# A change to a kernel

A Trainium2 kernel in raw Bass. Each change is traced through the code before it is run; then its result is given, and at the end why.

## The inputs

From the reference program:

~~~python
D_MODEL = 1024
BATCH = 1
SEQ = 1024
DEPTH = 2
N_META = 16
N_A_LAYERS = DEPTH // 2
N_B_LAYERS = DEPTH - N_A_LAYERS
POOL_WINDOWS = (2, 4, 8, 16)
N_POOL_GROUPS = len(POOL_WINDOWS)
POOL_GROUP_DIM = D_MODEL // N_POOL_GROUPS
HEAD_DIM = 64
N_Q_HEADS = D_MODEL // HEAD_DIM
N_KV_HEADS = max(1, N_Q_HEADS // 8)
GROUP = N_Q_HEADS // N_KV_HEADS
ATTN_DIM = N_Q_HEADS * HEAD_DIM
KV_DIM = N_KV_HEADS * HEAD_DIM
WINDOW = 128
BLOCK = 128
N_BUCKETS = 32
MAX_DISTANCE = 128
D_FF = (((8 * D_MODEL + 2) // 3 + 255) // 256) * 256
EPS = 1e-6
PAD_FRONT = (-N_META) % BLOCK
DEPTH_2 = 1
D_MIX = D_MODEL
D_A = D_MIX // 2
D_B = D_MIX - D_A
HEAD_A = 64
G_A = D_A // HEAD_A
HEAD_B = 64
H_B = D_B // HEAD_B
CHUNK = 128
DECAY_RANK = 64
ICLR_RANK = 64
LN_EPS = 1e-5
GN_EPS = 64e-5
ALPHA = (2 * DEPTH_2) ** 0.25
BETA = (8 * DEPTH_2) ** -0.25
N_COLS_A = 3 * D_A
N_COLS_B = 4 * D_B + DECAY_RANK + ICLR_RANK
N_COLS = N_COLS_A + N_COLS_B
_drawn_inputs = setup_inputs
def setup_inputs(seed=0):
    out = dict(first_inputs(seed))
    for name, value in second_inputs(seed + 1).items():
        if name != "x":
            out[name + "_2"] = value
    return out
def setup_inputs(seed=0):
    import zlib
    import numpy as np
    out = dict(_drawn_inputs(seed))
    spreads = {}
    factors = {'b_k': 24.984,
     'b_q': 3.522,
     'sinks': 8.0,
     'ln_v_g_2': 6.254,
     'ln_v_b_2': 28.554,
     'w_up_2': 4.854,
     'k_k_2': 25.876,
     'gn_g_2': 8.0,
     'gn_b_2': 42.921,
     'ln_b_2': 2.858,
     'b_spatial_2': 3.606}
    for name, (base, spread) in spreads.items():
        noise = np.random.default_rng([zlib.crc32(name.encode()), seed]).standard_normal(out[name].shape)
        drawn = base * np.exp(spread * noise) if base else spread * noise
        out[name] = __import__('jax').numpy.asarray(drawn.astype(out[name].dtype))
    for name, factor in factors.items():
        out[name] = (out[name] * factor).astype(out[name].dtype)
    return out
~~~

## The kernel

This version passes the check below. Parts that the changes do not touch are left out, as marked.

~~~python
import concourse.bass as bass
from concourse import mybir
from contextlib import ExitStack, contextmanager
from itertools import count, groupby
f32 = mybir.dt.float32
f32r = mybir.dt.float32r
ALU = mybir.AluOpType
ACT = mybir.ActivationFunctionType
P = 128
D = 1024
KC = D // P
SEQ = 1024
META = 16
NT = SEQ // P
TOK = META + SEQ
# ... lines 16 to 22 left out
PAD = P - META
NEG = -1e30
TILES_META = [(0, META)] + [(META + P * i, P) for i in range(NT)]
TILES_SEQ = [(P * i, P) for i in range(NT)]
SLICES_META = [(0, 348), (348, 346), (694, 346)]
# ... lines 28 to 79 left out
    same = (s // CHUNK) == (t // CHUNK)
# ... lines 81 to 123 left out
class Builder:
    def __init__(self, nc, ctx, ins, out):
        self.nc, self.ctx, self.ins, self.out = nc, ctx, ins, out
        self.eps = self.sb(ctx, "eps", [P, 1])
        self.ident = self.sb(ctx, "identity", [P, P])
        self.scopes = []
        self.first = self.sb(ctx, "first_weights", [P, 512])
# ... lines 131 to 134 left out
        self.Y = self.sb(ctx, "Y", [P, NT + 1, D])
# ... lines 136 to 141 left out
        first = self.first[:, :].rearrange("p (k f) -> p k f", f=P)
        return [first[:, 2 * i:2 * i + 2] for i in range(2)]
    def sb(self, ctx, name, shape, dt=f32, side="left"):
        return ctx.enter_context(self.nc.sbuf_tensor(name, shape, dt, side=side))
    def ps(self, ctx, name, shape, dt=f32):
# ... lines 147 to 167 left out
    def alloc_x(self, ctx, name, tokens, side="left"):
# ... lines 169 to 180 left out
def pool_stage(b, fetch, residual, store, post_gain, pre_gain, bias):
# ... lines 182 to 186 left out
    with b.stage() as ctx:
# ... lines 188 to 204 left out
        tp = b.ps(ctx, "pool_tp", [P, KC, P])
# ... lines 206 to 212 left out
        def cols(t):
# ... lines 214 to 220 left out
        with nc.Block() as block:
            @block.sync
            def _(sp):
# ... lines 224 to 228 left out
                def keep(t):
                    sp.wait_ge(s["x"], t + 1)
                    sp.dma_start(store[cols(t), :], b.Y[0:rows(t), t]).then_inc(s["stored"], 16)
# ... lines 232 to 241 left out
                sp.dma_start(b.ident[:, :], ins["cst"][:, C_ID:C_ID + P]).then_inc(s["gains"], 16)
# ... lines 243 to 266 left out
            def _(act):
                act.wait_ge(s["eps"], 1)
                def square(t, src, row, total, root):
# ... lines 270 to 272 left out
                    act.activation(st[0:r, row + 1, t:t + 1], st[0:r, row, t:t + 1], ACT.Sqrt, bias=b.eps[0:r], scale=1.0 / D).then_inc(s[root], 1)
# ... lines 274 to 278 left out
                for k in range(N + 5):
# ... lines 280 to 297 left out
                    if 0 <= t < N:
                        act.wait_ge(s["tp"], t + 1)
                        act.activation(b.XH[:, :, cols(t)], turned(t)[:, :, 0:rows(t)], ACT.Copy).then_inc(s["xh"], 1)
# ... lines 301 to 303 left out
            def _(dve):
# ... lines 305 to 307 left out
                def low(t):
                    if 0 <= t < N:
                        dve.wait_ge(s["xh"], t + 1)
                        dve.tensor_tensor(b.XL[:, :, cols(t)], turned(t)[:, :, 0:rows(t)], b.XH[:, :, cols(t)].bitcast(f32), ALU.subtract).then_inc(s["xl"], 1)
                inverted(0)
                inverted(1)
                for k in range(N + 5):
# ... lines 315 to 328 left out
                    if 0 <= t < N:
# ... lines 330 to 333 left out
                        if t >= 2:
                            dve.wait_ge(s["tp"], t - 1)
# ... lines 336 to 353 left out
            def _(pe):
# ... lines 355 to 360 left out
                for k in range(N + 4):
# ... lines 362 to 382 left out
                    if 0 <= t < N:
# ... lines 384 to 396 left out
                        last.then_inc(s["tp"], 1)
# ... lines 398 to 413 left out
class Tail:
    STEPS = 5
    def __init__(self, b, ctx, name, tiles, residual, store, post_gain, pre_gain=None, modulate=None, cols=None,
                 ready=None, junk=None, tp=None, sole=False, loads=2, slots=2, lag_2=2, lag_h=3, lag_l=None):
        self.b, self.tiles, self.residual, self.store = b, tiles, residual, store
# ... lines 419 to 421 left out
        self.cols = cols or (lambda t: slice(tiles[t][0], tiles[t][0] + tiles[t][1]))
        self.ready = ready or (lambda eng, t: None)
# ... lines 424 to 432 left out
        self.tp = tp if tp is not None else b.ps(ctx, name + "tp", [P, slots, KC, P])
# ... lines 434 to 465 left out
        s, Y, xn = self.s, self.b.Y, self.xn
# ... lines 467 to 477 left out
    def _square(self, act, t, row, total, root):
# ... lines 479 to 481 left out
        act.activation(st[0:r, row + 1, t:t + 1], st[0:r, row, t:t + 1], ACT.Sqrt, bias=self.b.eps[0:r], scale=1.0 / D).then_inc(self.s[root], 1)
    def scalar(self, act, k):
# ... lines 484 to 487 left out
        if 0 <= k - lag < self.N and not self.modulate:
# ... lines 489 to 491 left out
            if self.gpre is None:
                r = self.tiles[t][1]
                act.wait_ge(s["r2"], t + 1)
                if t >= 2:
                    act.wait_ge(s["tp"], t - 1)
                act.activation(self.xn[0:r, t % 2], self.b.Y[0:r, t], ACT.Copy, scale=self.st[0:r, 5, t:t + 1]).then_inc(s["xn"], 1)
        if 0 <= k - self.lag_h < self.N:
            t = k - self.lag_h
            for i, f in enumerate(self._halves(t)):
                act.wait_ge(s["tp"], t + i + 1)
                act.activation(self.b.XH[:, f, self.cols(t)], self.tp[:, t % self.slots, f, 0:self.tiles[t][1]], ACT.Copy).then_inc(s["xh"], 1)
    def vector(self, dve, k):
        s, st, Y, xn = self.s, self.st, self.b.Y, self.xn
# ... lines 505 to 527 left out
    def _low(self, dve, t):
        if 0 <= t < self.N:
            r, o = self.tiles[t][1], self.cols(t)
            for i, f in enumerate(self._halves(t)):
                dve.wait_ge(self.s["xh"], t + i + 1)
                dve.tensor_tensor(self.b.XL[:, f, o], self.tp[:, t % self.slots, f, 0:r], self.b.XH[:, f, o].bitcast(f32), ALU.subtract).then_inc(self.s["xl"], 1)
    def _second(self, dve, t):
        s, st, Y, xn = self.s, self.st, self.b.Y, self.xn
# ... lines 536 to 538 left out
        if self.modulate:
            dve.wait_ge(s["x"], t + 1)
            if t >= 2:
                dve.wait_ge(s["tp"], t - 1)
            dve.tensor_tensor(xn[0:r, t % 2], Y[0:r, t], self.scale[0:r], ALU.mult).then_inc(s["r2"], 1)
        else:
            dve.wait_ge(s["sd2"], t + 1)
            dve.reciprocal(st[0:r, 5, t:t + 1], st[0:r, 4, t:t + 1]).then_inc(s["r2"], 1)
            if self.gpre is not None:
                dve.wait_ge(s["r2"], t + 1)
                if t >= 2:
                    dve.wait_ge(s["tp"], t - 1)
# ... lines 551 to 553 left out
    def tensor(self, pe, t):
# ... lines 555 to 558 left out
        for half in self._halves(t):
            for f in range(half.start, half.stop):
                last = pe.transpose(self.tp[:, t % self.slots, f, 0:r], self.xn[0:r, t % 2, f * P:(f + 1) * P], self.b.ident[0:r, 0:r])
            last.then_inc(self.s["tp"], 1)
def ffn_stage(b, fetch, name, layer, tiles, slices, tail_lag, make_tail):
    nc, ins = b.nc, b.ins
    NS, NTL = len(slices), len(tiles)
# ... lines 566 to 570 left out
    wdn = ins["w_down"][layer]
    with b.stage() as ctx:
        rawd = b.sb(ctx, name + "rawd", [P, D])
        dH = b.sb(ctx, name + "dH", [P, 2, D], f32r)
        dL = b.sb(ctx, name + "dL", [P, 2, D], f32r)
        hH = b.sb(ctx, name + "hH", [P, 2, 2, TOK], f32r)
        hL = b.sb(ctx, name + "hL", [P, 2, 2, TOK], f32r)
        dn = b.ps(ctx, name + "dn", [P, 4, 512])
        w0H = b.sb(ctx, name + "w0H", [P, 2, KC, P], f32r)
        w0L = b.sb(ctx, name + "w0L", [P, 2, KC, P], f32r)
        with ExitStack() as early:
            w1H = b.sb(early, name + "w1H", [P, 2, KC, P], f32r)
            w1L = b.sb(early, name + "w1L", [P, 2, KC, P], f32r)
            raw = b.sb(early, name + "raw", [P, 2, KC, P])
            sg = b.sb(early, name + "sg", [P, 2, WMAX])
            hf = b.sb(early, name + "hf", [P, 2, WMAX])
            gu = b.ps(early, name + "gu", [P, 2, 2, 512])
# ... lines 588 to 594 left out
        def gate_src(q):
            return wgu[:, bass.ds(q, 1)].rearrange("p c k f -> p (c k) f")
        def up_src(q):
            return wgu[:, bass.ds(NQ + q, 1)].rearrange("p c k f -> p (c k) f")
        def down_src(q):
            return wdn[bass.ds(q * P, P), :]
        with nc.Block() as block:
# ... lines 602 to 688 left out
            def _(dve):
                def split_gate_up(q, slot, first=False):
                    if first:
                        for i in range(PIECES):
                            k = slice(2 * i, 2 * i + 2)
# ... lines 694 to 817 left out
QUARTER = 4 * P
def strassen_ffn(b, fetch, name, layer, off, NS, make_tail):
    nc, ins = b.nc, b.ins
    half = 512 + off // 2
# ... lines 822 to 826 left out
    wdn = ins["w_down"][layer]
    h_out = nc.dram_tensor(name + "hidden", [P, NQ, 2 * half], f32, kind="Internal").ap()
    fetched = 16 * b.fetched
    FIRST_TILE = 1 if off else 0
    with b.stage() as ctx:
        ps = b.ps(ctx, name + "ps", [P, 8, 512])
        with ExitStack() as early:
            with ExitStack() as plain:
                rawE_plain = b.sb(plain, name + "rawE_plain", [P, 8, QUARTER])
            lowE = b.sb(early, name + "lowE", [P, 8, QUARTER], f32r)
# ... lines 837 to 843 stand in the diff
        with ExitStack() as plain:
            ring_plain = b.sb(plain, name + "ring_plain", [P, R, 4, 512])
        ring = b.sb(ctx, name + "ring", [P, R, 4, 512], f32r)
        KB = b.sb(ctx, name + "kb", [P, HQ, 512])
        strips = b.sb(ctx, name + "strips", [P, 512]) if off else None
        Y = b.Y[:, :, :].rearrange("p t d -> p (t d)")
        rawO = Y[:, 0:8 * QUARTER].rearrange("p (s f) -> p s f", f=QUARTER)
        lowO = b.Y_rounded[:, 0:8 * QUARTER].rearrange("p (s f) -> p s f", f=QUARTER)
        highO = b.Y_rounded[:, 8 * QUARTER:15 * QUARTER].rearrange("p (s f) -> p s f", f=QUARTER)
# ... lines 853 to 858 stand in the diff
        s = {n: b.sem(ctx, name + n) for n in ("r0", "chi", "clo", "cls", "sv", "sh", "sl", "t", "hi", "lo", "prod", "cp", "c", "g1", "g2", "h", "chain",
                                               "ad", "h2", "l2", "pd", "ev", "acc", "last", "meta", "strips", "msum", "mout")}
        s_md = [b.sem(ctx, f"{name}md{p}") for p in range(2)]
        s_w = [[b.sem(ctx, f"{name}w{n}{p}") for n in "abc"] for p in range(2)]
        s_st = [[b.sem(ctx, f"{name}st{h}{p}") for h in range(2)] for p in range(2)]
        s_ld = [b.sem(ctx, f"{name}ld{r}") for r in range(R)]
        bank_a, bank_b = ((0, 1, 7, 2), (3, 4, 5, 6)) if off else ((4, 5, 6, 7), (0, 1, 2, 3))
        META_BANK = 6
        tp = ps[:, bank_b[0]:bank_b[0] + 4].rearrange("p (s c) (f t) -> p s (c f) t", s=2, t=P)
# ... lines 868 to 875 left out
        tail = make_tail(ctx, out_ready, tp)
        def group(g):
            return ps[:, NS * g:NS * (g + 1), 0:W]
# ... lines 879 to 892 left out
        PIECES_LO = (slice(0, 2), slice(2, 5, 2), slice(5, 7), slice(7, 8))
        PIECES_HI = (slice(0, 2), slice(2, 4), slice(4, 6), slice(6, 7))
        def src(q, upper, k):
            return wgu[:, bass.ds((NQ if upper else 0) + q, 1), QUARTER * k:QUARTER * (k + 1)].rearrange("p c f -> p (c f)")
        def src_both(q):
            return wgu[:, bass.ds(NQ + q, 1)].rearrange("p c (k f) -> p (c k) f", f=QUARTER)
        def hidden(q, i):
            return h_out[:, bass.ds(q, 1), half * i:half * (i + 1)].rearrange("p c t -> p (c t)")
        def hidden_tiles(q, i):
            return h_out[:, q, off + 512 * i:off + 512 * (i + 1)]
        def down(q, f):
            return wdn[P * q:P * (q + 1), 512 * f:512 * (f + 1)]
# ... lines 905 to 940 left out
        def sources(n):
            p, j = steps[n]
            both = [(slice(0, 2), ring_plain[:, n % R, 0:2])]
            if p in ("P5", "P6"):
                return [(slice(0, 1), KS[:, j:j + 1]), (slice(1, 2), KB[:, j:j + 1])]
            if p == "P1" and j >= R:
                return [(slice(0, 1), ring_plain[:, n % R, 0:1]), (slice(1, 2), KB[:, j:j + 1])]
# ... lines 948 to 961 left out
        with nc.Block() as block:
            @block.sync
            def _(sp):
                def fetch_a(q, par):
                    sp.dma_start(raw[par][:, 0], src(q, False, 0)).then_inc(s_w[par][0], 16)
                def fetch_b(q, par):
                    sp.dma_start(raw[par][:, 3:5], src_both(q)).then_inc(s_w[par][1], 16)
# ... lines 969 to 975 stand in the diff
                def body(i, par, m, first=False, more=True):
                    if more:
                        sp.wait_ge(s["prod"], 7 * i + 1)
                        fetch_a(i + 4, par)
                    if off and par == 0:
                        sp.wait_ge(s["meta"], m + 2)
# ... lines 982 to 991 left out
                for k in range(2):
                    sp.dma_start(raw[0][:, 6, 2 * P * k:2 * P * (k + 1)], wgu[:, 0, QUARTER + 2 * P * k:QUARTER + 2 * P * (k + 1)]).then_inc(s_w[0][2] if k else s["r0"], 16)
# ... lines 994 to 997 left out
                if off:
# ... lines 999 to 1035 left out
                if off:
# ... lines 1037 to 1060 left out
            def _(act):
# ... lines 1062 to 1081 left out
                def classical_silu(q):
                    for i in range(2):
# ... lines 1084 to 1086 left out
                        act.activation(tm[:, 0, 3 * i], group(CLASSICAL[q][i]), ACT.Silu).then_inc(s["g1"], 1)
                def sum_high(n, at):
                    act.wait_ge(s["sv"], at)
                    act.activation(sx[:, n, 0], sx_plain[:, n, 1], ACT.Copy).then_inc(s["sh"], 1)
                def body(i, par, first=0, more=True):
# ... lines 1092 to 1096 left out
                    act.activation(tm[:, par, 0], group(a_group(par)), ACT.Copy).then_inc(s["cp"], 1)
# ... lines 1098 to 1101 left out
                    act.activation(tm[:, par, 2], group(C_GROUP), ACT.Copy).then_inc(s["cp"], 1)
# ... lines 1103 to 1106 left out
                    if off:
                        act.wait_ge(s["meta"], half_of(i, par) + 2)
                    act.activation(tm[:, par, 1], group(a_group(par)), ACT.Copy).then_inc(s["cp"], 1)
# ... lines 1110 to 1113 left out
                    act.activation(tm[:, par, 0], tm[:, par, 0], ACT.Silu).then_inc(s["g1"], 1)
                    act.wait_ge(s["prod"], 7 * i + 7)
                    act.activation(tm[:, par, 3], group(a_group(par)), ACT.Silu).then_inc(s["g2"], 1)
# ... lines 1117 to 1135 left out
                act.activation(quarter(b.XH, 0, 1), tm[:, 1].rearrange("p a n w -> p a (n w)"), ACT.Copy).then_inc(s["sh"], 1)
# ... lines 1137 to 1151 left out
                def copies(first, banks, half_rows, feature, wait_tail=False):
                    for t in range(4):
                        act.wait_ge(s["pd"], 4 * first + t + 1)
                        act.activation(b.Y[:, FIRST_TILE + 4 * half_rows + t, 512 * feature:512 * (feature + 1)], ps[:, banks[t]], ACT.Copy).then_inc(s["ev"], 1)
# ... lines 1156 to 1158 left out
                done = {HQ + AHEAD: (HQ - 1, bank_a, 0, 0), 2 * HQ + AHEAD: (2 * HQ - 1, bank_b, 1, 1), 3 * HQ + AHEAD: (3 * HQ - 1, bank_a, 0, 1)}
                tails = 0
                for n in range(R - 1, len(steps)):
                    if n in done:
                        copies(*done[n])
                    if off and n == 2 * R:
                        act.wait_ge(s["meta"], N // 2 + 2)
                        for x in range(4):
                            act.activation(strips[32 * x:32 * x + META], ps[32 * x:32 * x + META, META_BANK], ACT.Copy).then_inc(s["strips"], 1)
                        for x in range(2):
                            act.wait_ge(s["msum"], x + 1)
                            act.activation(b.Y[0:META, 0, 512 * x:512 * (x + 1)], ps[0:META, bank_b[x]], ACT.Copy).then_inc(s["mout"], 1)
                    if n >= P4_FIRST + R - FIRST_TILE and tails < EARLY:
                        tail.scalar(act, tails)
                        tails += 1
                    step_high(n)
                for t in range(4):
                    act.wait_ge(s["pd"], 4 * OUTER + t + 1)
                    act.activation(b.Y[:, FIRST_TILE + 4 + t, 0:512], ps[:, bank_a[t]], ACT.Copy).then_inc(s["last"], 1)
                    tail.scalar(act, tails + t)
                for k in range(tails + 4, tail.N + tail.STEPS):
                    tail.scalar(act, k)
            @block.vector
            def _(dve):
                def classical_low():
                    for k in range(2):
                        f = slice(2 * P * k, 2 * P * (k + 1))
                        dve.wait_ge(s["chi"], k + 1)
                        dve.tensor_tensor(low[0][:, 0, f], b.first[:, f], high[0][:, 0, f].bitcast(f32), ALU.subtract).then_inc(s["clo"], 1)
                    for k in range(2):
                        f = slice(2 * P * k, 2 * P * (k + 1))
# ... lines 1190 to 1198 left out
                def classical_hidden(q):
                    for i in range(2):
                        dve.wait_ge(s["g1"], 2 * q + i + 1)
                        dve.wait_ge(s["cls"], 4 * q + 3 + i)
                        if q:
                            dve.wait_ge(s_st[0][i], 16 * q)
                            if off:
                                dve.wait_ge(s["meta"], 1)
                        dve.tensor_tensor(tm[:, 0, 1 + i], tm[:, 0, 3 * i], group(CLASSICAL[q][2 + i]), ALU.mult).then_inc(s["h"], 1)
                s2 = tm[:, 1].rearrange("p a n w -> p a (n w)")
# ... lines 1209 to 1211 left out
                def combine(out, x, y, op, at):
                    dve.wait_ge(s["sv"], at)
# ... lines 1214 to 1236 left out
                def at(m, par):
                    return (16 * (m + 1) if par == 0 else 16 * (m + 2), 16 * (m + 2), 16 * (m + 2))
                def body(i, par, m, wait=True, more=True):
                    o = 1 - par
                    if more:
                        made_sums(o, i + 1, wait, *at(m + par, o))
# ... lines 1243 to 1246 left out
                    dve.tensor_tensor(tm[:, par, 1], tm[:, par, 1], group(C_GROUP), ALU.add).then_inc(s["c"], 1)
# ... lines 1248 to 1250 left out
                    dve.tensor_tensor(tm[:, par, 2], tm[:, par, 2], group(a_group(par)), ALU.add).then_inc(s["c"], 1)
# ... lines 1252 to 1254 left out
                    dve.tensor_tensor(tm[:, par, 0], tm[:, par, 0], group(C_GROUP), ALU.add).then_inc(s["c"], 1)
                    dve.wait_ge(s["g1"], 4 + i + 1)
                    dve.tensor_tensor(tm[:, par, 1], tm[:, par, 1], tm[:, par, 0], ALU.mult).then_inc(s["h"], 1)
                    dve.wait_ge(s["g2"], i + 1)
                    dve.tensor_tensor(tm[:, par, 2], tm[:, par, 2], tm[:, par, 3], ALU.mult).then_inc(s["h"], 1)
# ... lines 1260 to 1272 left out
                made_sums(0, 0, False, *at(0, 0))
# ... lines 1274 to 1297 left out
                def add_out(first, banks, half_rows, feature, ev):
                    for t in range(4):
# ... lines 1300 to 1302 left out
                        dve.tensor_tensor(y, y, ps[:, banks[t]], ALU.add).then_inc(s["acc"], 1)
                done = {4 * HQ + AHEAD: (4 * HQ - 1, bank_b, 0, 1, 8), 5 * HQ + AHEAD: (5 * HQ - 1, bank_a, 1, 1, 4), 6 * HQ + AHEAD: (6 * HQ - 1, bank_b, 0, 0, 0)}
# ... lines 1305 to 1315 left out
            def _(pe):
                def matmul3(o, wh, wl, xh, xl, first, last):
                    pe.matmul(o, wh, xh, start=first, stop=False, skip_group_check=True)
                    pe.matmul(o, wh, xl, start=False, stop=False, skip_group_check=True)
                    return pe.matmul(o, wl, xh, start=False, stop=last, skip_group_check=True)
                def classical_part(q, upper, i, ks):
                    for k in ks:
                        at_raw, at_high = ((0, 0), (6, 5), (3, 1), (4, 3))[2 * upper + k // 4]
                        f = slice(P * (k % 4), P * (k % 4 + 1))
                        for n in range(NS):
                            t = slice(half * i + W * n, half * i + W * (n + 1))
                            o = ps[:, NS * CLASSICAL[q][2 * upper + i] + n, 0:W]
                            mm = matmul3(o, high[q][:, at_high, f], low[q][:, at_raw, f], b.XH[:, k, t], b.XL[:, k, t], k == 0, k == KC - 1)
                    if ks[-1] == KC - 1:
                        mm.then_inc(s["cls"], 1)
# ... lines 1331 to 1337 stand in the diff
                        pe.wait_ge(s["clo"], k // 2 + 1)
                        for i in range(2):
                            classical_part(0, 0, i, (k, k + 1))
                    pe.wait_ge(s["clo"], 5)
                    classical_part(0, 1, 0, range(KC))
                    pe.wait_ge(s["g1"], 1)
                    classical_part(0, 1, 1, range(KC))
                def classical_second():
# ... lines 1346 to 1350 left out
                    if off:
                        pe.wait_ge(s_md[0], 16)
# ... lines 1353 to 1358 left out
                def meta_pair(m):
                    pe.wait_ge(s["h"], 4 * m + 7)
                    pe.wait_ge(s_md[0], 16 * (m + 2))
                    pe.wait_ge(s_md[1], 16 * (m + 2))
                    meta_down(0, 0, False)
                    meta_down(1, 2, False).then_inc(s["meta"], 1)
                def product(p, par, g, fresh):
                    xh, xl = operand(p)
                    for n in range(NS):
                        t = slice(W * n, W * (n + 1))
                        for k in range(4):
                            f = slice(P * k, P * (k + 1))
                            last = matmul3(ps[:, NS * g + n, 0:W], high[par][:, p, f], low[par][:, RAW[p], f], xh[:, k, t], xl[:, k, t], fresh and k == 0, k == 3)
                    last.then_inc(s["prod"], 1)
                def body(i, par, m, first=0):
# ... lines 1374 to 1386 left out
                    if off and first == 1:
                        pe.wait_ge(s["h"], 3)
                        pe.wait_ge(s_md[1], 16)
                        meta_down(0, 2, True).then_inc(s["meta"], 1)
                    elif off and par == 0:
# ... lines 1392 to 1407 left out
                def tile(n, t, bank, fresh, last):
                    r = n % R
                    f = slice(P * t, P * (t + 1))
                    ah, al = ring[:, r, 2, f], ring[:, r, 0, f]
                    bh, bl = ring[:, r, 3], ring[:, r, 1]
                    o = ps[:, bank]
                    pe.matmul(o, ah, bh, start=fresh, stop=False, skip_group_check=True)
                    pe.matmul(o, ah, bl, start=False, stop=False, skip_group_check=True)
                    return pe.matmul(o, al, bh, start=False, stop=last, skip_group_check=True)
                def emptied(p, t):
# ... lines 1418 to 1420 left out
                    if p == "P1" and off:
                        pe.wait_ge(s["c"], 3 * N)
                    if p == "P5":
                        pe.wait_ge(s["g2"], N)
                        if off:
# ... lines 1426 to 1435 left out
                for n in range(OUTER):
                    p, j = steps[n]
                    pe.wait_ge(s["l2"], split_at[n + 1])
                    for t in range(4):
                        if j == 0:
                            emptied(p, t)
                        bank = (bank_b if p in ("P5", "P3", "P2") else bank_a)[t]
                        tile(n, t, bank, j == 0 and p in ("P1", "P5", "P2"), j == HQ - 1).then_inc(s["pd"], 1)
                    if off and n == 1:
                        meta_pair(N // 2 - 1)
                    if off and n == R:
                        for x in range(2):
                            for y in range(2):
                                at = slice(32 * x + 64 * y, 32 * x + 64 * y + META)
                                if y == 0:
                                    pe.wait_ge(s["strips"], 4)
                                mm = pe.matmul(ps[0:META, bank_b[x]], b.ident[at, at], strips[at], start=(y == 0), stop=(y == 1))
                            mm.then_inc(s["msum"], 1)
                    if n >= OUTER - 3 - FIRST_TILE:
                        tail.tensor(pe, n - (OUTER - 3 - FIRST_TILE))
                pe.wait_ge(s["l2"], split_at[-1])
                for t in range(4):
                    for n in range(OUTER, len(steps)):
                        mm = tile(n, t, bank_a[t], False, n == len(steps) - 1)
                    mm.then_inc(s["pd"], 1)
                    if t == 2:
                        tail.tensor(pe, EARLY - 1)
                for t in range(EARLY, tail.N):
# ... lines 1464 to 1478 left out
def project_features(b, fetch, name, chunks, small, evac_act, evac_dve=None, raws=3, guests=(), banks=4, within=False):
    M = len(chunks)
    units = [(m, n, c0, w) for m in range(M) for n, (c0, w) in enumerate(chunks[m][1])]
    of = [[u for u in range(len(units)) if units[u][0] == m] for m in range(M)]
# ... lines 1483 to 1485 left out
    def ready(m):
# ... lines 1487 to 1489 left out
    def pair(i):
        return slice(2 * i, 2 * i + 2)
    with b.stage(within) as ctx:
# ... lines 1493 to 1495 left out
        pr = b.ps(ctx, name + "pr", [P, banks, 512])
# ... lines 1497 to 1507 left out
        with b.nc.Block() as block:
            @block.sync
            def _(sp):
# ... lines 1511 to 1514 left out
                for m in range(M):
                    if m >= raws:
                        sp.wait_ge(s["lo"], ready(m - raws))
# ... lines 1518 to 1563 left out
            def _(dve):
# ... lines 1565 to 1579 left out
                def split(m):
                    dve.wait_ge(s["hi"], ready(m))
# ... lines 1582 to 1601 left out
            def _(pe):
                done = s["dve"] if evac_dve else s["act"]
                for m in range(M):
                    for guest in guests:
                        guest.tensor(pe, m)
                    if m:
                        pe.wait_ge(s["lo"], ready(m))
# ... lines 1609 to 1625 left out
def project_tokens(b, fetch, name, weights, parts, small, evac, on_act=False, slots=2, raws=3, make_tail=None, order=None, side=None):
    order = order or list(range(parts))
    LAG = 3
    with b.stage() as ctx:
# ... lines 1630 to 1632 left out
        pr = b.ps(ctx, name + "pr", [P, 4, 512])
# ... lines 1634 to 1829 left out
        Y = b.Y[:, :, :].rearrange("p t d -> p (t d)")
# ... lines 1831 to 1873 left out
                dve.tensor_scalar(self.w[0][0:1, 512 * c:512 * (c + 1)], self.pm[:, c % 2], 1.0 if c // 2 == 1 else 0.0, None, ALU.add).then_inc(s["row"], 1)
# ... lines 1875 to 1921 left out
def attention_stage(b, KT, V, QT, bias_rows, sinks):
# ... lines 1923 to 1925 left out
    with b.stage() as ctx:
# ... lines 1927 to 1931 left out
        tp = b.ps(ctx, "attn_tp", [P, 2, 4, P])
        op = b.ps(ctx, "op", [P, 2, 512])
        s = {n: b.sem(ctx, "attn_" + n) for n in ("qk", "max", "nm", "dm", "exp", "es", "den", "rd", "pn", "tp", "pT", "pv", "xh", "xl", "mask")}
# ... lines 1935 to 1939 left out
        with nc.Block() as block:
            @block.tensor
            def _(pe):
                for k in range(LAST):
# ... lines 1944 to 1954 left out
                    if 3 <= k < U + 3:
# ... lines 1956 to 1962 left out
                        last.then_inc(s["tp"], 1)
# ... lines 1964 to 2017 left out
            def _(act):
                for k in range(1, LAST):
                    if k < U + 1:
# ... lines 2021 to 2023 left out
                        if u >= 4:
                            act.wait_ge(s["tp"], u - 3)
# ... lines 2026 to 2030 left out
                    if 3 <= k < U + 3:
                        u = k - 3
                        act.wait_ge(s["tp"], u + 1)
                        if u >= 2:
                            act.wait_ge(s["pv"], u - 1)
                        act.activation(pT[:, u % 2], tp[:, u % 2], ACT.Copy).then_inc(s["pT"], 1)
# ... lines 2037 to 2043 left out
def layer1_mixer(b, residual_out, x1, ada_rows, bias_table):
    ins = b.ins
    with b.stage() as ctx:
# ... lines 2047 to 2051 left out
        with b.stage() as c2:
# ... lines 2053 to 2068 left out
            def evac(act, m, n, c0, w, bank, _, u):
                cols = slice(P + c0, P + c0 + w) if c0 < SEQ else slice(PAD, P)
                if m == 0:
                    act.activation(KT[0:HD, 0, cols], bank[0:HD], ACT.Identity, bias=bk[0:HD]).then_inc(kvg.kv, 1)
                    act.activation(KT[HD:P, 1, cols], bank[HD:P], ACT.Identity, bias=bk[HD:P]).then_inc(kvg.kv, 1)
                    act.wait_ge(kvg.kv, 2 * n + 2)
                    return None
                if m == 1:
                    act.activation(VT[:, cols], bank, ACT.Identity, bias=bv[:, :]).then_inc(kvg.kv, 1)
# ... lines 2078 to 2129 left out
        row = lambda x, i: x[:, i].rearrange("p (g o) -> p g o", o=1).broadcast_to([P, NT * GA, HD])
        tiles = lambda x: x[:, :].rearrange("p (o f) -> p o f", o=1).broadcast_to([P, NT, DA])
# ... lines 2132 to 2174 left out
class GateGuest(Guest):
# ... lines 2176 to 2188 left out
        self.cols = b.sb(ctx, "gate_cols", [P, 5, 4])
# ... lines 2190 to 2213 left out
    def sync(self, sp, m):
        ins, s = self.b.ins, self.s
        if m == 1:
# ... lines 2217 to 2219 left out
            for i, n in enumerate(("a0_2", "k_k_2", "k_a_2", "r_k_2")):
                sp.dma_start(self.cols[:, i], ins[n]).then_inc(s["in"], 16)
# ... lines 2222 to 2241 left out
    def scalar_step(self, act, m):
        s, gp, cols = self.s, self.gp, self.cols
# ... lines 2244 to 2246 left out
        if 2 <= m < 6:
# ... lines 2248 to 2251 left out
            for h in range(2):
                act.activation(self.a[:, c, 512 * h:512 * (h + 1)], gp[:, 2 * h + 1], ACT.Sigmoid, bias=cols[:, 0, c:c + 1]).then_inc(s["rate"], 1)
# ... lines 2254 to 2263 left out
        if 3 <= m < 7:
# ... lines 2265 to 2269 left out
            act.activation(self.PB[:, 12 + c], self.PB[:, 4 + c], ACT.Copy, scale=cols[:, 1, c:c + 1]).then_inc(s["raw"], 1)
# ... lines 2271 to 2283 left out
    def vector(self, dve, m):
        s, gp, cols, PB = self.s, self.gp, self.cols, self.PB
        if m == 2:
            dve.wait_ge(s["in"], 176)
            dve.tensor_scalar(cols[:, 4], cols[:, 2], -1.0, 1.0, ALU.mult, ALU.add).then_inc(s["cols"], 1)
# ... lines 2289 to 2299 left out
        if 3 <= m < 7:
            c = m - 3
            dve.wait_ge(s["cols"], 1)
# ... lines 2303 to 2306 left out
            dve.scalar_tensor_tensor(self.part, self.a[:, c], cols[:, 2, c:c + 1], PB[:, 4 + c], ALU.mult, ALU.mult).then_inc(s["part"], 1)
            dve.wait_ge(s["raw"], c + 1)
            dve.wait_ge(s["part"], c + 1)
            dve.scalar_tensor_tensor(PB[:, 4 + c], PB[:, 4 + c], cols[:, 4, c:c + 1], self.part, ALU.mult, ALU.add).then_inc(s["key"], 1)
# ... lines 2311 to 2325 left out
        if 9 <= m < 13:
# ... lines 2327 to 2333 left out
            dve.scalar_tensor_tensor(self.staged[c % 2], PB[:, c], cols[:, 3, c:c + 1], PB[:, 4 + c], ALU.mult, ALU.mult).then_inc(s["rk"], 1)
# ... lines 2335 to 2417 left out
def recurrence_stage(b, PB, kk, ab, lw, tris, later):
# ... lines 2419 to 2423 left out
    with b.stage() as ctx:
# ... lines 2425 to 2440 left out
        S = b.sb(ctx, "S", [P, 4, H])
# ... lines 2442 to 2469 left out
        def at(e, q):
# ... lines 2471 to 2493 left out
        with nc.Block() as block:
# ... lines 2495 to 2695 left out
            def _(pe):
# ... lines 2697 to 2808 left out
                def chain(t, n):
# ... lines 2810 to 2821 left out
                    elif n in ("sa0", "sa1"):
# ... lines 2823 to 2827 left out
                        for c in range(4):
                            for e in range(2):
                                mm = pe.matmul(ch[at(e, q), head(e, c)], WT[rows(e), q, c], S[rows(e), c], start=True, stop=True)
                    elif n in ("st0", "st1"):
                        dd.wait(pe, t, f"sa{q}1")
                        for c in range(4):
                            for i, right in ((2, T[:, t % 3, 3]), (1, SA)):
                                for e in range(2):
                                    mm = pe.matmul(ch[rows(e), H * c:H * (c + 1)], T[at(e, q), t % 3, i, head(e, c)], right[at(e, q), head(e, c)], start=(i == 2), stop=(i == 1))
                    else:
                        da.wait(pe, t, "rk")
                        dd.wait(pe, t, "sx1" if q else "sa01")
                        for c in range(4):
                            for i, left in ((0, SA), (1, T[:, t % 3, 3])):
                                for e in range(2):
                                    mm = pe.matmul(yp[rows(e), P * c + H * q:P * c + H * (q + 1)], left[at(e, q), head(e, c)], RBK[at(e, q), t % 3, i, head(e, c)],
                                                   start=False, stop=(i == 1), skip_group_check=True)
# ... lines 2845 to 2888 left out
def recurrent_output(b, PB, bv, later, joined, gates):
    nc, ins = b.nc, b.ins
    y, gated = PB[:, 0:4], PB[:, 12:16]
    with b.stage() as ctx:
# ... lines 2893 to 2895 left out
        cols = b.sb(ctx, "gn_cols", [P, 2, 4])
        sq = b.sb(ctx, "gn_sq", [P, 8, 512])
        sd = b.sb(ctx, "gn_sd", [8, 2, 2, 512])
        pp = b.ps(ctx, "gn_ps", [P, 4, 512])
# ... lines 2900 to 2906 left out
        def sl(i):
            return i % 4, slice(512 * (i // 4), 512 * (i // 4 + 1))
        with nc.Block() as block:
            @block.sync
            def _(sp):
                sp.dma_start(ind[:, :, :], ins["cst"][:, C_IND:C_BACK].rearrange("p (f h) -> p f h", h=8)).then_inc(s["in"], 16)
                sp.dma_start(back[:, :, :], ins["cst"][0:8, C_BACK:C_TRIX64].rearrange("h (f p) -> h f p", p=P)).then_inc(s["in"], 16)
                sp.dma_start(cols[:, 0], ins["gn_g_2"]).then_inc(s["in"], 16)
                sp.dma_start(cols[:, 1], ins["gn_b_2"]).then_inc(s["in"], 16)
# ... lines 2916 to 2940 left out
            def _(act):
# ... lines 2942 to 2949 left out
                for i in range(8):
                    c, t = sl(i)
                    act.wait_ge(s["dve"], i + 1)
                    act.activation(y[:, c, t], y[:, c, t], ACT.Identity, bias=cols[:, 1, c:c + 1], scale=cols[:, 0, c:c + 1]).then_inc(s["aff"], 1)
# ... lines 2954 to 2971 left out
def join_stage(b, PB, a):
    nc = b.nc
    gate = PB[:, 12:16]
    with b.stage() as ctx:
        tp = b.ps(ctx, "join_tp", [P, 2, 4, P])
        s_tp, s_h, s_l, s_gh, s_gl = (b.sem(ctx, "join_" + n) for n in ("tp", "h", "l", "gh", "gl"))
        with nc.Block() as block:
            @block.tensor
            def _(pe):
                for t in range(NT):
                    if t >= 2:
                        pe.wait_ge(s_l, t - 1)
                    for c in range(4):
                        mm = pe.transpose(tp[:, t % 2, c], a[:, t, P * c:P * (c + 1)], b.ident[:, :])
                    mm.then_inc(s_tp, 1)
            @block.scalar
            def _(act):
                for t in range(NT):
# ... lines 2990 to 2993 left out
                    act.activation(b.XH[:, 0:4, P * t:P * (t + 1)], tp[:, t % 2], ACT.Copy).then_inc(s_h, 1)
            @block.vector
            def _(dve):
                for t in range(NT):
# ... lines 2998 to 3002 left out
                    o = (slice(None), slice(0, 4), slice(P * t, P * (t + 1)))
                    dve.tensor_tensor(b.XL[o], tp[:, t % 2], b.XH[o].bitcast(f32), ALU.subtract).then_inc(s_l, 1)
class FinalTail:
# ... lines 3006 to 3008 left out
    def __init__(self, b, ctx, x, out, ready):
        self.b, self.x, self.out, self.ready = b, x, out, ready
        self.rx = b.sb(ctx, "fin_x", [P, self.XS, 512])
        self.z = b.sb(ctx, "fin_z", [P, 2, D])
        self.g = b.sb(ctx, "fin_g", [P, D])
        self.be = b.sb(ctx, "fin_b", [P, D])
# ... lines 3015 to 3019 left out
        self.pieces = [(t, slice(0, D)) for t in range(NT - 1)] + [(NT - 1, slice(512 * h, 512 * (h + 1))) for h in range(2)]
# ... lines 3021 to 3023 left out
    def sync(self, sp):
        s, N = self.s, len(self.pieces)
        for u in range(2 * NT + 5):
# ... lines 3027 to 3032 left out
            if i >= 0:
                t, cols = self.pieces[i]
                sp.wait_ge(s["o"], i + 1)
                sp.dma_start(self.out[0, P * t:P * (t + 1), cols], self.b.Y[:, t, cols]).then_inc(s["out"], 16)
# ... lines 3037 to 3039 left out
    def scalar(self, act, k):
# ... lines 3041 to 3043 left out
        if k < NT:
# ... lines 3045 to 3049 left out
            for t, cols in self.pieces:
                if t == k:
                    act.activation(self.z[:, t % 2, cols], self.b.Y[:, t, cols], ACT.Identity, bias=self.sd[:, 2, t:t + 1], scale=self.sd[:, 1, t:t + 1]).then_inc(s["c"], 1)
# ... lines 3053 to 3059 left out
    def vector(self, dve, k):
# ... lines 3061 to 3066 left out
        for i, (t, cols) in enumerate(self.pieces):
            if t == k - 1:
                dve.wait_ge(s["c"], i + 1)
                dve.tensor_tensor(z[:, t % 2, cols], z[:, t % 2, cols], self.g[:, cols], ALU.mult).then_inc(s["n"], 1)
                dve.wait_ge(s["n"], i + 1)
                dve.tensor_tensor(self.b.Y[:, t, cols], z[:, t % 2, cols], self.be[:, cols], ALU.add).then_inc(s["o"], 1)
# ... lines 3073 to 3079 left out
def second_block(b, x4, ada_rows, right):
    nc, ins = b.nc, b.ins
    gate = ada_rows[0, 2 * D:3 * D]
# ... lines 3083 to 3085 left out
    PB = b.sb(left, "PB", [P, NB, SEQ])
    bonus_out = nc.dram_tensor("bonus", [P, 4, SEQ], f32, kind="Internal").ap()
    gate_out = nc.dram_tensor("gates", [P, 3, SEQ], f32, kind="Internal").ap()
# ... lines 3089 to 3091 left out
    with ExitStack() as ctx:
        bv = b.sb(ctx, "bonus_in", [P, 4, SEQ])
# ... lines 3094 to 3096 left out
        gates = b.sb(ctx, "gates_in", [P, 3, SEQ])
        a = b.Y[:, 0:4].rearrange("p a (t f) -> p (a t) f", f=DA)
        recurrent_output(b, PB, bv, (gates[:, :, :], gate_out), (a, out_a), [gates[:, c] for c in range(3)] + [b.Y[:, NT]])
    with ExitStack() as right:
        b.alloc_x(right, "b3", SEQ, "right")
# ... lines 3102 to 3104 left out
        project_tokens(b, lambda sp: None, "w_out_", ins["w_out_2"], 2, [(gate_rows, rows_of(gate))],
                       lambda dve, c, t, bank: dve.tensor_tensor(b.Y[:, t, 512 * c:512 * (c + 1)], bank, gate_rows[:, 512 * c:512 * (c + 1)], ALU.mult),
                       make_tail=lambda ctx, ready: FinalTail(b, ctx, x4, b.out, ready))
def program(nc, ins, out):
    with ExitStack() as ctx:
        b = Builder(nc, ctx, ins, out)
        b.s_first = b.sem(ctx.enter_context(b.stage()), "first_weights")
        meta, x = ins["meta_tokens"], ins["x"]
        with ExitStack() as first:
            b.alloc_x(first, "b1", TOK, "right")
            bias_table = BiasTable(b)
            pool_stage(b, lambda sp: fetch_gate(b, sp, 0), lambda t: meta if t == 0 else x[0, P * (t - 1):P * t, :], b.res[0], ins["norm_mix_post"][0], ins["norm_ffn_pre"][0], bias_table)
            def fetch_keys(sp):
# ... lines 3118 to 3126 stand in the diff
            shift, scale1 = (ada_rows[0, D * i:D * (i + 1)] for i in range(2))
            strassen_ffn(b, lambda sp: b.fetch_first(sp, ins["w_in_2"][0:P, 512:1024]), "f1", 1, 0, 1, lambda ctx, ready, tp: Tail(
                b, ctx, "p3", TILES_SEQ, lambda t: x3[P * t:P * (t + 1), :], x4, ins["norm_ffn_post"][1], modulate=(scale1, shift), lag_2=1, lag_h=2, lag_l=3, ready=ready, tp=tp))
            second_block(b, x4, ada_rows, first)
def kernel(**inputs):
    import concourse.bacc as bacc
# ... lines 3133 to 3136 left out
    out = nc.dram_tensor("out", (1, SEQ, D), f32, kind="ExternalOutput").ap()
# ... lines 3138 to 3140 left out
~~~

## The check

Each version is built for the chip and then run in the instruction-level simulator with its race detector on. The run must end, and the outputs must be finite and agree with the reference within bounds. A version can fail by a data race, a semaphore race, a deadlock, NaN or inf, wrong values, a read of memory that it has not written, or a refusal by the build. The simulator fills memory that was never written with NaN and refuses most reads of bytes that still belong to an earlier tile.

## Change 1, to the kernel above

~~~diff
--- before.py
+++ after.py
@@ -837,7 +837,7 @@
             highE = b.sb(early, name + "highE", [P, 7, QUARTER], f32r)
             b.sb(early, name + "gap", [P, 512])
             tm = b.sb(early, name + "tm", [P, 2, 4, NS, W])
-            md = b.sb(early, name + "md", [P, 2, D]) if off else None
+            md_odd = b.sb(early, name + "md", [P, D]) if off else None
             with ExitStack() as plain:
                 sx_plain = b.sb(plain, name + "sx_plain", [P, 3, 2, 4, half])
             sx = b.sb(early, name + "sx", [P, 3, 2, 4, half], f32r)
@@ -853,6 +853,7 @@
         raw, low, high = (rawE_plain[:, :, :], rawO), (lowE[:, :, :], lowO), (highE[:, :, :], highO)
         xh_flat = b.XH_plain[:, :, :].rearrange("p k t -> p (k t)")
         xl_flat = b.XL_plain[:, :, :].rearrange("p k t -> p (k t)")
+        md = (Y[:, 15 * QUARTER:15 * QUARTER + D], md_odd[:, :]) if off else None
         KS = xh_flat[:, 0:HQ * 512].rearrange("p (j f) -> p j f", f=512)
         KA = xl_flat[:, 0:HQ * 512].rearrange("p (j f) -> p j f", f=512)
         stg = tuple(x[:, HQ * 512:(HQ + R) * 512].rearrange("p (r f) -> p r f", f=512) for x in (xh_flat, xl_flat))
@@ -969,7 +970,7 @@
                 def fetch_c(q, par):
                     sp.dma_start(raw[par][:, 6], src(q, False, 1)).then_inc(s_w[par][2], 16)
                 def fetch_down(q, par):
-                    sp.dma_start(md[:, par], wdn[bass.ds(q * P, P), :]).then_inc(s_md[par], 16)
+                    sp.dma_start(md[par], wdn[bass.ds(q * P, P), :]).then_inc(s_md[par], 16)
                 def store(q, par, i, n):
                     sp.wait_ge(s["h"], n + i + 1)
                     sp.dma_start(hidden(q, i), tm[:, par, 1 + i].rearrange("p n w -> p (n w)")).then_inc(s_st[par][i], 16)
@@ -1331,7 +1332,7 @@
                 def meta_down(par, strip, first):
                     for x in range(2):
                         at = 32 * (strip + x)
-                        mm = pe.matmul(ps[at:at + META, META_BANK], tm[:, par, 1, 0, 0:META], md[:, strip // 2, 512 * x:512 * (x + 1)], start=first, stop=True, skip_group_check=True)
+                        mm = pe.matmul(ps[at:at + META, META_BANK], tm[:, par, 1, 0, 0:META], md[strip // 2][:, 512 * x:512 * (x + 1)], start=first, stop=True, skip_group_check=True)
                     return mm
                 def classical_first():
                     for k in range(0, KC, 2):
@@ -3118,9 +3119,9 @@
                 b.fetch_first(sp, ins["w_k"].rearrange("(k p) f -> p k f", p=P)[:, 0:4])
                 sp.dma_start(b.gains_kv[:, :], ins["gains_kv"]).then_inc(b.s_first, 16)
                 b.fetched += 1
-            ffn_stage(b, fetch_keys, "f0", 0, TILES_META, SLICES_META, 2, lambda ctx, ready: Tail(
+            strassen_ffn(b, fetch_keys, "f0", 0, META, 2, lambda ctx, ready, tp: Tail(
                 b, ctx, "p1", TILES_META, lambda t: b.res[0][TILES_META[t][0]:TILES_META[t][0] + TILES_META[t][1], :], b.res[1], ins["norm_ffn_post"][0], lag_2=1, lag_h=2, lag_l=3,
-                cols=lambda t: slice(P * (t - 1), P * t) if t else slice(SEQ, TOK), ready=ready))
+                cols=lambda t: slice(P * (t - 1), P * t) if t else slice(SEQ, TOK), ready=ready, tp=tp))
             ada_rows = nc.dram_tensor("ada_rows", [1, 3 * D], f32, kind="Internal").ap()
             layer1_mixer(b, b.res[1], b.res[2], ada_rows, bias_table)
             x3, x4 = b.res[2], b.res[3]
~~~

### Trace

1. Hunks in order.
- Hunk 1: SBUF `md` [P, 2, D] becomes `md_odd` [P, D], saving 4 KiB per partition.
- Hunk 2: `md[0]` is `Y[:, 15*QUARTER:15*QUARTER+D]`, flat columns 7680 to 8703 of `b.Y`; `md[1]` is `md_odd`.
- Hunk 3: `fetch_down` writes `md[par]` and increments `s_md[par]`.
- Hunk 4: `meta_down` reads `md[strip // 2]` as moving operand, writing PSUM bank `META_BANK` = 6.
- Hunk 5: layer 0 calls `strassen_ffn` with off = 16 and NS = 2 instead of `ffn_stage`. The passing program calls it only with off = 0, so every `if off` branch becomes live.

2. Placement of `md[0]`. `Y` holds 9·1024 = 9216 columns. `rawO` and `lowO` take 0 to 4095 and `highO` takes 4096 to 7679, so 7680 to 8703 is in bounds and disjoint from them. It covers the upper half of tile 7 and the lower half of tile 8. Do output writes meet a pending read of `md[0]`? With FIRST_TILE = 1, `copies(2*HQ-1, bank_b, 1, 1)` writes `Y[:, 7, 512:1024]` after `pd`. That follows P5 on TensorE, which is issued after `meta_pair(N // 2 - 1)` at n == 1. The Trainium skill ("TensorE: Matmul & The Clock Gate") states that matmuls start and end in program order, so this closes. The first fetch against `keep(t)` of the pool stage, which reads `b.Y`, depends on the stage boundary, and those lines are left out.

3. Shapes. half = 520, and 2·520 = 1040 = TOK. `classical_part` slices `half*i + W*n`, which gives W = 260 for NS = 2, within one bank. `group(g)` spans banks 2g and 2g+1. `hidden_tiles(q, 1)` ends at 16+1024 = 1040. With D_FF = 2816, NQ = 22; taking HQ as 11, `stg` needs (11+R)·512 ≤ 8·1040 = 8320, which holds up to R = 5. R is left out.

4. SBUF space. Printed live tensors in the early phase, in bytes per partition: `XH`+`XL` at least 66560, `Y` 36864, `lowE` 16384 (if it aliases `rawE_plain`), `highE` 14336, gap 2048, `tm` 8320, `md_odd` 4096, `sx` 49920, `first` 2048, `ident` 512. The sum is 201088, against about 212992 usable. Other tensors are left out, so the total cannot be finished. The margin is about 11.6 KiB before them.

5. `meta_down` operands. All are fp32 SBUF over 128 partitions, M = 16 and N = 512, with outputs starting at partitions 0, 32, 64 and 96. With `first` true, each matmul clears only its own quadrant of bank 6, so the strips do not destroy each other's bits. Bank 6 lies in `group(3)`; the values of `CLASSICAL`, `C_GROUP` and `a_group` are left out. Both x read `tm[:, par, 1, 0, 0:META]`, which holds tokens 0 to 15, the meta tokens.

6. `s_md` counts. `classical_second` waits for `s_md[0]` ≥ 16, the first body waits for `s_md[1]` ≥ 16, and `meta_pair(m)` waits for 16(m+2) on both. The refetch is behind `sp.wait_ge(s["meta"], m + 2)`. Each slot has its own semaphore, and the printed counts agree.

7. The strip sum at n == R.
- ScalarE copies four strips and increments `strips` to 4. TensorE waits for 4.
- x = 0: `at` is 0:16 for y = 0 and 64:80 for y = 1. Both write `ps[0:16, 3]`, first with start=True, then with start=False.
- x = 1: `at` is 32:48 and then 96:112, both into `ps[0:16, 4]`.
- The only wait is under `if y == 0`, before the first matmul of each pair. Nothing stands between the two matmuls.
- The operands' start partition sets the row tile, so each pair comes from two different row tiles into one bank and quadrant.

Does program order cover this pair? The Trainium skill ("PSUM — Partial Sum Buffer") states that different row tiles may not access the same bank at the same time and that software must synchronise them. It also reports a measured collision error for such writes. Small-K row tiles overlap in execution even though they start and end in order. No printed line separates the pair, so this is a PSUM bank conflict on every schedule.

8. Contrast with `recurrence_stage`. Its accumulating pairs also alternate `at(e, q)`, but `ch[rows(e), ...]` moves the output partitions with e, and the two matmuls onto one region share `at(e, q)`. That code gives no cover for step 7.

9. Remaining places. P5 reuses banks 3 to 6 after the `if off` branch in `emptied`, whose body is left out. `strips` is allocated after `early` closes, and it is written before it is read, on exactly the rows read.

10. Weighing. A build refusal for space would come first, but the printed sum fits and the rest is unknown. The aliasing of `md[0]` against the output writes closes in step 2. The row-tile pair in step 7 is newly live, fully printed and unsynchronised. The forecast is a PSUM bank conflict at the strip sum, with a build refusal second.

Verdict before the run: it fails with a data race (chance of passing: 22 in 100).

### Result

The version failed with a data race.

~~~text
PsumBankConflict: PSUM bank conflict (core 0): PE WRITE(f0ps) and the earlier PE WRITE(f0ps) both use PSUM bank 3, partitions 0-31, and nothing orders them: the earlier instruction is PE instruction #4291 and engine PE is only synchronized with PE instructions through #4278. PSUM collision: two Tensor Engine matmuls from different row tiles (stationary operands at SBUF partitions 0 and 64, tiling mode 32x32) write the same PSUM bank quadrant (partitions 0-15 and 0-15) without ordering. The PE array runs different row tiles of one tiling mode concurrently; on trn2 this is NRT error 1004 (PSUM_COLLISION) at 4 or more fp32 columns per matmul and silently wrong sums at 1-2 columns.
Prior Instruction I-4653 :  PE Matmult wait:S[f0strips]>=4 out=[dt.float32@f0ps_set+1536:[[4096, 16], [1, 512]]] in=[dt.float32@f0strips_set:[[512, 16], [1, 512]], dt.float32@identity_set:[[128, 16], [1, 16]]] start_tensor_calc=True stop_tensor_calc=False tile_size=(32, 32) tile_position=(0, 0) 
Current Instruction I-4654 :  PE Matmult out=[dt.float32@f0ps_set+1536:[[4096, 16], [1, 512]]] in=[dt.float32@f0strips_set+32768:[[512, 16], [1, 512]], dt.float32@identity_set+8256:[[128, 16], [1, 16]]] start_tensor_calc=False stop_tensor_calc=True tile_size=(32, 32) tile_position=(64, 0)  update:S[f0msum]++1
~~~

## Trying a fix

Step 7 found it. The message's bank 3 is `bank_b[0]`, and partitions 0 and 64 are x = 0's two slices. I-4653 waits `strips` ≥ 4; I-4654 waits for nothing. The x = 1 pair, 32 and 96 into bank 4, needs the same completion wait.

~~~diff
--- before.py
+++ after.py
@@ -859,5 +859,5 @@
         stg = tuple(x[:, HQ * 512:(HQ + R) * 512].rearrange("p (r f) -> p r f", f=512) for x in (xh_flat, xl_flat))
         s = {n: b.sem(ctx, name + n) for n in ("r0", "chi", "clo", "cls", "sv", "sh", "sl", "t", "hi", "lo", "prod", "cp", "c", "g1", "g2", "h", "chain",
-                                               "ad", "h2", "l2", "pd", "ev", "acc", "last", "meta", "strips", "msum", "mout")}
+                                               "ad", "h2", "l2", "pd", "ev", "acc", "last", "meta", "strips", "mhalf", "msum", "mout")}
         s_md = [b.sem(ctx, f"{name}md{p}") for p in range(2)]
         s_w = [[b.sem(ctx, f"{name}w{n}{p}") for n in "abc"] for p in range(2)]
@@ -1451,4 +1451,7 @@
                                 if y == 0:
                                     pe.wait_ge(s["strips"], 4)
+                                else:
+                                    mm.then_inc(s["mhalf"], 1)
+                                    pe.wait_ge(s["mhalf"], x + 1)
                                 mm = pe.matmul(ps[0:META, bank_b[x]], b.ident[at, at], strips[at], start=(y == 0), stop=(y == 1))
                             mm.then_inc(s["msum"], 1)
~~~

Each second matmul now waits for its partner's completion, in both pairs. `mhalf` reaches 1 and then 2, and its second increment is issued after the first wait. The counts of `msum` stay as they were for every reader. The patch costs one semaphore and cannot block, since the wait follows its own producer. The main risk is a later fault in the newly live path, in `emptied`, the tail or the pool stage boundary, whose lines are partly left out. Chance of passing: 72 in 100.

The patched version passed the check.

The run confirms that both pairs pass once each second matmul waits for its partner's completion; the patched version was not run on a chip. The patch cures the fault and leaves every count of `msum` alone. It gives up the overlap inside each pair, and TensorE's queue also holds the x = 1 pair behind the x = 0 wait. The forecast's doubts about `emptied`, the tail and the stage boundary concerned partly left-out lines, and this check reported no fault there.

## Why change 1 failed

The rule comes from the Trainium skill ("PSUM — Partial Sum Buffer"): matmuls from different row tiles may not access one PSUM bank at the same time, and software has to order them. Before the change `strassen_ffn` was called only with off = 0, so the strip sum was never emitted. A chip would be harmed too: the page reports error 1004 at four or more fp32 columns, and these matmuls write 512 (not run on a chip).

The trace in hindsight. Step 7 decided it and holds.

Step 4 is false: "`tm` 8320" should be 2·4·2·260·4 = 16640 bytes. The sum is 209408, not 201088, and the margin is about 3,400 bytes, not "about 11.6 KiB". The kernel built, which settles the space doubt.

Step 3 guessed `HQ` and inferred W. Steps 2, 5, 6, 8 and 9 rested partly on left-out lines: the stage boundary, the group numbers, the `s_md` fetches, `at` and `rows`, and `emptied`. The patched version keeps the `md[0]` alias and passes, so the check accepts it. The trace named no second fault, and the run showed none.

To carry over. When a change switches on a branch that no earlier call reached, check each small-K matmul in it: where two of one tiling mode write one PSUM bank and quadrant from operands at different start partitions, look for an explicit drain between them, or a wait that rests on the first one's completion, directly or through another engine.
